# A change to a kernel

A Trainium2 kernel in raw Bass. Each change is traced through the code before it is run; then its result is given, and at the end why.

## The inputs

From the reference program:

~~~python
D_MODEL = 1024
BATCH = 1
SEQ = 1024
DEPTH = 2
DEC_BATCH = 1
DEC_SEQ = 64
PAST_LEN = 256
CHUNK = 64
MIX_W = D_MODEL
W_A = MIX_W // 2
W_B = MIX_W - W_A
HD_A = 64
N_HEADS_A = W_A // HD_A
N_KV_A = 2
N_IDX = 4
IDX_DIM = 64
MAX_TOPK = 256
HD_B = 128
N_HEADS_B = W_B // HD_B
Q_BLOCK = 128
ROPE_THETA = 10000.0
EPS = 1e-6
IDX_SCALE = (IDX_DIM ** -0.5) * (N_IDX ** -0.5)
IN_SIZES = (W_A, N_KV_A * HD_A, N_KV_A * HD_A, W_A,
            N_IDX * IDX_DIM, IDX_DIM, N_IDX,
            W_B, W_B, W_B, W_B)
IN_W = sum(IN_SIZES)
kernel_name = 'hymba_dsa_retention_stream_step'
_drawn_inputs = setup_inputs
def setup_inputs(seed: int = 0) -> dict:
    key = jax.random.key(seed)
    ks = jax.random.split(key, 16)
    f32 = jnp.float32
    D = D_MODEL
    return {
        'x_prompt': jax.random.normal(ks[0], (BATCH, SEQ, D), f32),
        'x_sample': jax.random.normal(ks[1], (DEC_BATCH, DEC_SEQ, D), f32),
        'cache_k_a': jax.random.normal(ks[2], (DEPTH, DEC_BATCH, PAST_LEN, N_KV_A, HD_A), f32),
        'cache_v_a': jax.random.normal(ks[3], (DEPTH, DEC_BATCH, PAST_LEN, N_KV_A, HD_A), f32),
        'cache_kidx_a': jax.random.normal(ks[4], (DEPTH, DEC_BATCH, PAST_LEN, IDX_DIM), f32),
        'state_s_b': 0.5 * jax.random.normal(ks[5], (DEPTH, DEC_BATCH, N_HEADS_B, HD_B, HD_B), f32),
        'c_prompt': jax.random.normal(ks[6], (BATCH, D), f32),
        'c_sample': jax.random.normal(ks[7], (DEC_BATCH, D), f32),
        'w_ada': 0.5 * (D ** -0.5) * jax.random.normal(ks[8], (DEPTH, D, 3 * D), f32),
        'b_ada': 0.02 * jax.random.normal(ks[9], (DEPTH, 3 * D), f32),
        'g_pre': 1.0 + 0.05 * jax.random.normal(ks[10], (DEPTH, D), f32),
        'w_in': (D ** -0.5) * jax.random.normal(ks[11], (DEPTH, D, IN_W), f32),
        'w_out': (MIX_W ** -0.5) * jax.random.normal(ks[12], (DEPTH, MIX_W, D), f32),
        'g_post': 1.0 + 0.05 * jax.random.normal(ks[13], (DEPTH, D), f32),
    }
def setup_inputs(seed=0):
    import zlib
    import numpy as np
    out = dict(_drawn_inputs(seed))
    spreads = {}
    factors = {}
    for name, (base, spread) in spreads.items():
        noise = np.random.default_rng([zlib.crc32(name.encode()), seed]).standard_normal(out[name].shape)
        drawn = base * np.exp(spread * noise) if base else spread * noise
        out[name] = __import__('jax').numpy.asarray(drawn.astype(out[name].dtype))
    for name, factor in factors.items():
        out[name] = (out[name] * factor).astype(out[name].dtype)
    return out
~~~

## The kernel

This version passes the check below. Parts that the changes do not touch are left out, as marked.

~~~python
from contextlib import ExitStack
import numpy as np
import concourse.bass as bass
from concourse import mybir
ALU = mybir.AluOpType
ACT = mybir.ActivationFunctionType
F32 = mybir.dt.float32
F32R = mybir.dt.float32r
BF16 = mybir.dt.bfloat16
I32 = mybir.dt.int32
P = 128
D = 1024
KT = D // P
DEPTH = 2
SEQ = 1024
DEC = 64
PAST = 256
PT_ = SEQ // P
NT = PT_ + 1
SAMPLE = PT_
CHUNK = 64
HD = 64
TURN_QUARTER = 2
QUARTERS = 4
NKV = 2
GROUP = 4
NHB = 4
TOPK = 256
# ... lines 29 to 35 left out
Q_A, K_A, V_A, G_A, Q_I, Q_B, G_END = 0, 512, 640, 768, 1280, 1604, 3652
KIND = ["idx"] + ["ret"] * NHB + ["gate"] + ["att"] * NKV + ["out"] * 2
WIDTH = [324] + [512] * 5 + [384] * 2 + [512] * 2
NCH = len(KIND)
STEPS = DEPTH * NCH * NT
RET0, GATE, ATT0, OUT0, OUT1 = 1, 5, 6, 8, 9
SAMPLE_KEYS = SEQ
KEY_BLOCKS = PT_ + PAST // P + 1
SAMPLE_BLOCK = KEY_BLOCKS - 1
NKEYS = KEY_BLOCKS * P
# ... lines 46 to 49 left out
COLUMN = {t: n for n, t in enumerate(ON_DVE + ON_ACT)}
# ... lines 51 to 53 left out
def step_of(l, c, t):
    return (l * NCH + c) * NT + t
def lct(g):
    return g // (NCH * NT), g // NT % NCH, g % NT
def kind(g):
    return KIND[lct(g)[1]] if 0 <= g < STEPS else None
# ... lines 60 to 62 left out
        if kind(g) in kinds:
# ... lines 64 to 68 left out
ATT = ordinals(("att",))
GATES = ordinals(("gate",))
HILO = ordinals(("idx", "att"))
# ... lines 72 to 132 left out
def has_cache_turn(i):
    return kind(i) in ("idx", "att") and lct(i)[2] == SAMPLE - 1
# ... lines 135 to 140 left out
def last_logit(g):
    n = valid_keys(lct(g)[2]) if kind(g) == "idx" else blocks_of(lct(g)[2])[1] * P
    last = GROUP - 1 if kind(g) == "idx" else heads_of(g) - 1
    if shared_part(g):
        return "l", g, last, 0
    return dots_unit(g, last, len(key_parts(n)) - 1)[0]
# ... lines 147 to 163 left out
def shared_part(g):
    if kind(g) != "att" or lct(g)[2] == SAMPLE:
        return None
    parts = att_parts(g)
    return len(parts) - 1 if parts[-1][1] <= 256 else None
def dots_unit(g, h, p):
    m = att_parts(g)[p][1] if kind(g) == "att" else 0
    if p == shared_part(g):
        return ("l", g, h % 2, p), m * (h // 2)
    return ("l", g, h, p), 0
# ... lines 174 to 179 left out
def dots_at(i, q):
# ... lines 181 to 186 left out
    if kind(g) == "att":
        parts = att_parts(g)
    elif kind(g) == "idx" and lct(g)[2] in SEARCHED:
        parts = key_parts(valid_keys(lct(g)[2]))
# ... lines 191 to 200 left out
    before = sum(n for k, n in ADA_QUOTA.items() if k < g)
# ... lines 202 to 209 left out
def weight_slice(g):
    C, t = g // NT, g % NT
# ... lines 212 to 221 left out
    turns, logits = ["vec"], []
# ... lines 223 to 255 left out
PART_AT = {part: n for n, part in enumerate((g, p) for g in ATT_STEPS for p in range(len(att_parts(g))))}
# ... lines 257 to 268 left out
    if kind(g) not in ("ret", "gate"):
# ... lines 270 to 288 left out
class Ring:
    def __init__(self, banks, at, full, taken):
        self.banks, self.at, self.full, self.taken = banks, at, full, taken
    def place(self, key):
        return self.at[key] % len(self.banks), self.at[key] // len(self.banks)
    def bank(self, key):
        return self.banks[self.place(key)[0]]
    def wait_free(self, eng, key):
        slot, turn = self.place(key)
        if turn:
            eng.wait_ge(self.taken[slot], turn)
    def wait_full(self, eng, key):
        slot, turn = self.place(key)
        eng.wait_ge(self.full[slot], turn + 1)
    def wait_taken(self, eng, key):
        slot, turn = self.place(key)
        eng.wait_ge(self.taken[slot], turn + 1)
    def filled(self, ins, key):
        ins.then_inc(self.full[self.place(key)[0]], 1)
    def take(self, ins, key):
        ins.then_inc(self.taken[self.place(key)[0]], 1)
class Stores:
    def __init__(self, sem):
        self.sem, self.issued = sem, 0
# ... lines 313 to 318 left out
def build(nc, x_prompt, x_sample, cache_k_a, cache_v_a, cache_kidx_a, state_s_b, c_prompt, c_sample,
# ... lines 320 to 323 left out
    with ExitStack() as ctx:
        def sb(name, shape, dt=F32):
            return ctx.enter_context(nc.sbuf_tensor(name, shape, dt))
        def sem(name):
            return ctx.enter_context(nc.semaphore(name))
        ret_dram = nc.dram_tensor("ret_dram", (NT, P, 512), F32, kind="Internal").ap()
        att_dram = nc.dram_tensor("att_dram", (NT, P, 512), F32, kind="Internal").ap()
        gates_dram = nc.dram_tensor("gates_dram", (NT, P, 512), F32, kind="Internal").ap()
        x_dram = nc.dram_tensor("x_dram", (NT, P, D), F32, kind="Internal").ap()
        h_hi = sb("h_hi", [P, KT, NT * P], F32R)
        h_lo = sb("h_lo", [P, KT, SEQ], F32R)
# ... lines 335 to 342 stand in the diff
        U = sb("U", [P, 6016])
        cos_b = sb("cos_b", [P, PT_, 64])
        sin_b = sb("sin_b", [P, PT_, 2, 64])
        ident = sb("ident", [P, P])
        causal = sb("causal", [P, P])
# ... lines 348 to 363 left out
        row_sum = sb("row_sum", [P, 3, GROUP])
        inv_sum = sb("inv_sum", [P, GROUP])
# ... lines 366 to 421 left out
        def mask(t):
            n = blocks_of(t)[1] * P // 2
            o = sum(blocks_of(u)[1] * P // 2 for u in range(t))
            return score[:, o:o + n].bitcast(BF16)
        def bank(name):
            return ctx.enter_context(nc.psum_tensor(name, [P, 512], F32))
        proj = [bank("proj0"), bank("proj1")]
        spare = bank("spare")
        out_bank = bank("out_bank")
        logit_banks = [bank("logit0"), bank("logit1")]
        ada_banks = proj + logit_banks
        turn_banks = [bank("turn0"), bank("turn1")]
# ... lines 434 to 456 left out
        w_hi_ready = sem("w_hi_ready")
        w_lo_ready = sem("w_lo_ready")
# ... lines 459 to 462 left out
        proj_taken = sem("proj_taken")
        low_copied = sem("low_copied")
        sample_summed = sem("sample_summed")
        rope_done = sem("rope_done")
# ... lines 467 to 472 stand in the diff
        logit_taken = [sem(f"logit_taken{n}") for n in range(RB)]
        att_full = [sem(f"att_full{n}") for n in range(3)]
        att_taken = [sem(f"att_taken{n}") for n in range(3)]
        relu_used = sem("relu_used")
# ... lines 477 to 504 left out
        turns = Ring(turn_banks, TURN_AT, turn_full, turn_taken)
        idx_turns = Ring([out_bank], IDX_TURN_AT, [idx_turned], [idx_turn_taken])
        logits = Ring(logit_banks, LOGIT_AT, logit_full, logit_taken)
        att_logits = Ring([*logit_banks, spare], ATT_LOGIT_AT, att_full, att_taken)
        def turns_of(g):
            return idx_turns if kind(g) == "idx" else turns
        def ada_row(n):
# ... lines 512 to 517 stand in the diff
            return P if t < SAMPLE else DEC
        def x_slot(n):
            return n % 3
        def x_before(n):
            return [m for m in range(n) if x_slot(m) == x_slot(n)]
# ... lines 523 to 538 left out
        def low_half(t, u):
            if t == SAMPLE:
                return h_hi[:, 4 * u:4 * u + 4, t * P + DEC:(t + 1) * P]
# ... lines 542 to 544 left out
        def out_ordinal(g):
            l = lct(g)[0]
            return 1 + (RET[g] + l * NKV * NT if g in RET else (l + 1) * NHB * NT + ATT[g])
        def keys_stored_before(g):
            return 16 * sum(1 for k in HILO if k < g and ROPE[k] % 2 == ROPE[g] % 2)
        def x_ordinal(l, t):
            return (l + 1) * NT + t
        def wait_keys_free(eng, g):
            n = HILO[g]
            last_use = n - n % NT - 2 if n % NT < SAMPLE else n - NT
            for m in {n - 2, last_use}:
                if m >= 0:
                    j = HILO_STEPS[m]
                    t = lct(j)[2]
                    if kind(j) == "att" or t in SEARCHED:
                        ring_of(j).wait_full(eng, last_logit(j))
# ... lines 561 to 565 left out
        def _(sp):
            def load_x(src_p, src_s, n, t):
                if t == SAMPLE:
                    sp.dma_start(xt(n)[0:DEC, :], src_s).then_inc(x_landed[x_slot(n)], 16)
# ... lines 570 to 575 left out
            def load_raw(n):
# ... lines 577 to 584 left out
                elif KIND[c] == "ret":
                    part = src[:, Q_B:G_END].rearrange("p (s h n) -> p s h n", s=4, h=NHB)
# ... lines 587 to 633 left out
            for i in range(-1, STEPS + 2):
# ... lines 635 to 644 left out
                if kind(i) in ("idx", "att"):
# ... lines 646 to 651 left out
                    else:
                        h = c - ATT0
                        dst = k_prompt[l, 0, t * P:(t + 1) * P, h, :] if t < SAMPLE else k_sample[l, 0, :, h, :]
                        blk = t if t < SAMPLE else SAMPLE_BLOCK
# ... lines 656 to 658 left out
                if kind(i + 1) in ("idx", "att") and lct(i + 1)[2] == 2:
                    l, c, t = lct(i + 1)
                    before = [k for k in range(i + 1) if has_cache_turn(k)]
                    if before:
                        turns.wait_full(sp, ("cache", before[-1]))
# ... lines 664 to 672 left out
                if kind(i + 1) == "ret" and lct(i + 1)[2] == 4:
                    l, c, _ = lct(i + 1)
                    if c > RET0:
                        sp.wait_ge(out_full, RET[i + 1] // NT * NT)
                        logits.wait_taken(sp, ("kv", step_of(l, c - 1, SAMPLE)))
                    else:
                        sp.wait_ge(h_lo_ready, hidden_half(l, SAMPLE, 1) + 1)
                    sp.dma_start(state_in, state_s_b[l, 0, c - RET0]).then_inc(state_landed, 16)
# ... lines 681 to 767 left out
        def _(pe):
            def ada(bank_, grp, k, src):
                at = 32 * ((grp + k) % 4)
# ... lines 771 to 777 left out
            def turn(key, pieces, ring=turns):
                ring.wait_free(pe, key)
                for n, piece in enumerate(pieces):
                    ins = nc.tensor.transpose(ring.bank(key)[:, n * P:(n + 1) * P], piece, ident[:])
                ring.filled(ins, key)
            def project(g, quarter):
                C = g // NT
                w = WIDTH[C % NCH]
# ... lines 786 to 796 left out
                for k in range(quarter * per, (quarter + 1) * per):
                    s = C * KT + k
                    pe.wait_ge(w_lo_ready, s + 1)
                    hi, lo = w_hi[:, s % WS, 0:w], w_lo[:, s % WS, 0:w]
                    out = proj[g % 2][:, 0:w]
                    tile = slice(t * P, (t + 1) * P)
# ... lines 803 to 808 left out
            def dot_keys(i, q):
                g, t = i - 1, lct(i - 1)[2]
                k0 = blocks_of(t)[0] * P
                parts = key_parts(valid_keys(t)) if kind(g) == "idx" else att_parts(g)
                heads = dots_at(i, q)
                ring = ring_of(g)
                if heads[0] == (0, 0) and lct(g)[1:] == (ATT0, 0):
                    for key in [k for k in LOGITS if k[1] < g][-RB:]:
                        logits.wait_taken(pe, key)
                    pe.wait_ge(ada_copied, len(ADA_GROUPS))
                if heads[0] == (0, 0) and lct(g)[1:] == (0, SEARCHED[0]) and lct(g)[0]:
                    for key in [k for k in ATT_LOGITS if k[1] < g][-3:]:
# ... lines 821 to 837 stand in the diff
                for p, (a, m) in enumerate(att_parts(g)):
                    if (p == len(att_parts(g)) - 1) != final:
                        continue
                    turn(("p", g, h, p), [probs[n % 4][:, a + b:a + b + P] for b in range(0, m, P)])
            def weigh_values(g):
                l, c, t = lct(g)
                first, nblk = blocks_of(t)
# ... lines 845 to 847 left out
                for p, (a, m) in enumerate(att_parts(g)):
                    for h in range(heads_of(g)):
                        turns.wait_taken(pe, ("p", g, h, p))
                    part = 2 * (PART_AT[g, p] % 2)
                    for b in range(m // P):
                        kb = a // P + b
                        v = values[:, c - ATT0, first + kb, :]
                        for pair in (0, 1):
                            p_ = probsT[part + pair][:, 0:heads_of(g) // 2, b * P:(b + 1) * P]
                            ins = nc.tensor.matmul(out_bank[HD * pair:HD * pair + HD, 0:P * heads_of(g) // 2], v, p_,
                                                   start=(kb == 0), stop=(kb == nblk - 1))
                    ins.then_inc(pv_done, 1)
            def turn_back(g):
                n = ATT[g]
                pe.wait_ge(gate_scaled, n + 1)
                turn(("o", g), [gate_in[:, n % 2, b * P:(b + 1) * P] for b in range(heads_of(g) // 2)])
            def middle(g, q):
                t = lct(g)[2]
                if q == 0 and (kind(g) == "idx" and t in SEARCHED or kind(g) == "att"):
                    turns_of(g).wait_taken(pe, ("q", g))
                    if t == SAMPLE:
                        turns.wait_taken(pe, ("cache", g - 1))
# ... lines 870 to 874 left out
                if kind(g) == "ret" and q == 1:
                    turns.wait_taken(pe, ("q", g))
                    qk = qkT[:, RET[g] % 3, :]
                    logits.wait_free(pe, ("att", g))
                    logits.filled(nc.tensor.matmul(logits.bank(("att", g))[:, 0:P], qk[:, P:2 * P], qk[:, 0:P],
                                                   start=True, stop=True), ("att", g))
# ... lines 881 to 892 left out
            def late(g):
# ... lines 894 to 898 left out
                logits.wait_taken(pe, ("att", g))
# ... lines 900 to 949 left out
            for i in range(-1, STEPS + 2):
                for q in range(QUARTERS):
# ... lines 952 to 974 left out
                    if q == TURN_QUARTER and kind(i) in ("idx", "ret", "att"):
                        pe.wait_ge(rope_done, ROPE[i] + 1)
                        src = turned[:, ROPE[i] % 2, :]
                        turn(("q", i), [src[:, 0:P], src[:, P:2 * P]] +
                             ([] if kind(i) == "ret" else
                              [src[:, 256:384]]), turns_of(i))
                    if q == TURN_QUARTER and has_cache_turn(i):
                        n = sum(1 for k in range(i + 1) if has_cache_turn(k))
                        pe.wait_ge(cache_landed, 32 * n)
                        turn(("cache", i), [cache_rows[:, b].rearrange("p s e -> p (s e)") for b in range(2)])
                for l, t in hidden_turns(i):
                    turn_hidden(l, t)
                if gate_spread(i):
                    l, s = gate_spread(i)
                    pe.wait_ge(mods_ready, 1)
                    for u in (0, 1):
                        key = ("gg", l, s, u)
                        turn(key, [post_gate[:, l, 4 * u + b, s:s + 1].to_broadcast([P, P]) for b in range(4)])
        @block.scalar
        def _(act):
# ... lines 995 to 1009 left out
            nc.scalar.activation(silu_c[:, :, 0:2].rearrange("p k s -> p s k"),
                                 turns.bank("vec")[:, 0:2 * KT].rearrange("p (s k) -> p s k", s=2), ACT.Silu)
            turns.take(nc.scalar.activation(vec[:, 0:nv_rows], turns.bank("vec")[:, 0:nv_rows], ACT.Copy), "vec")
# ... lines 1013 to 1018 left out
            def split_weights(s):
                n = RAW_AT[("w", s)]
                C = s // KT
                w = WIDTH[C % NCH]
# ... lines 1023 to 1028 stand in the diff
                    act.wait_ge(proj_done, step_of(l - 1, OUT1, t) + 1)
                for u in (0, 1):
                    turns.wait_taken(act, ("h", l, t, u))
                    nc.scalar.activation(high_half(t, u), by_slice(xn(l, t)[:, u * 512:(u + 1) * 512], t),
                                         ACT.Copy).then_inc(h_hi_ready, 1)
            def take_projection(g):
# ... lines 1035 to 1037 left out
                if kind(g - 1) == "idx" and kind(g) == "ret":
                    act.wait_ge(proj_taken, g)
                if t == SAMPLE:
# ... lines 1041 to 1043 left out
                    act.wait_ge(rope_done, sum(1 for k in ROPE if k < g))
                    nc.scalar.activation(sample_low[:, 0:w], src[DEC:P, 0:w], ACT.Copy).then_inc(low_copied, 1)
                    act.wait_ge(sample_summed, g // NT + 1)
                if kind(g) in ("idx", "ret", "att"):
# ... lines 1048 to 1053 left out
                if kind(g) == "idx":
                    if l and t == 1:
                        act.wait_ge(x_squared, 2 * NT * (l + 1))
                    if HILO[g] >= 4 and relus_through(g - 4):
                        act.wait_ge(relu_used, relus_through(g - 4))
                    if t == SAMPLE:
                        nc.scalar.activation(w_idx[0:DEC, t % 4, :], src[0:DEC, 320:324], ACT.Copy, scale=IDX_SCALE)
                        nc.scalar.activation(w_idx[DEC:P, t % 4, :], src[0:DEC, 320:324], ACT.Copy,
                                             scale=IDX_SCALE).then_inc(index_weights_ready, 1)
                    else:
                        nc.scalar.activation(w_idx[:, t % 4, :], src[:, 320:324], ACT.Copy,
                                             scale=IDX_SCALE).then_inc(index_weights_ready, 1)
                elif kind(g) == "ret":
                    r = RET[g]
                    if r >= 9 and t + NT * (c - RET0) >= 9:
                        act.wait_ge(ret_out, (r - 9) // 3 + 1)
                    elif t == 0 and c == RET0 and l:
# ... lines 1071 to 1073 left out
                    nc.scalar.activation(dst[:, 0:384], src[:, 0:384], ACT.Copy).then_inc(proj_taken, 1)
# ... lines 1075 to 1080 left out
                elif kind(g) == "att":
                    blk = t if t < SAMPLE else SAMPLE_BLOCK
                    nc.scalar.activation(values[:, c - ATT0, blk, :], src[:, 320:384], ACT.Copy)
                    nc.scalar.activation(dst[:, 0:320], src[:, 0:320], ACT.Copy).then_inc(proj_taken, 1)
                else:
                    half = c - OUT0
                    if half == 0:
# ... lines 1088 to 1094 left out
                    if g == STEPS - 1:
                        square(src[:], squares[:, t, 0, half:half + 1], last_squared, 1, square_dump)
                        nc.scalar.activation(dst, src[:], ACT.Copy).then_inc(proj_taken, 1)
                    else:
                        nc.scalar.activation(dst, src[:], ACT.Copy)
                        square(src[:], squares[:, t, 0, half:half + 1], proj_taken, g + 1, square_dump)
# ... lines 1101 to 1106 left out
            def take_turn(g):
                ring = turns_of(g)
                ring.wait_full(act, ("q", g))
                src = ring.bank(("q", g))
                if kind(g) == "ret":
# ... lines 1112 to 1114 left out
                    turns.take(nc.scalar.activation(qkT[:, r % 3, :], src[:, 0:256], ACT.Copy), ("q", g))
                    t = lct(g)[2]
                    which, h = 3 if t == SAMPLE else 2, lct(g)[1] - RET0
                    if r >= 2:
                        logits.wait_full(act, ("kv", RET_STEPS[r - 2]))
                    nc.scalar.activation(k_dec[:, r % 2, :], turned[:, ROPE[g] % 2, P:2 * P], ACT.Copy,
                                         scale=cols[:, which, h:h + 1]).then_inc(k_dec_ready, 1)
                    return
                t = lct(g)[2]
# ... lines 1124 to 1145 stand in the diff
                    key = ("p", g, h, p)
                    u = PART_AT[g, p]
                    turns.wait_full(act, key)
                    if u >= 2:
                        act.wait_ge(pv_done, u - 1)
                    turns.take(nc.scalar.activation(probsT[2 * (u % 2) + h % 2][:, h // 2, 0:m], turns.bank(key)[:, 0:m],
                                                    ACT.Copy), key)
            def copy_out(g):
                act.wait_ge(pv_done, PART_AT[g, len(att_parts(g)) - 1] + 1)
                if ATT[g]:
                    turns.wait_taken(act, ("o", ATT_STEPS[ATT[g] - 1]))
                w = P * heads_of(g) // 2
                nc.scalar.activation(out_T[:, 0:w], out_bank[:, 0:w], ACT.Copy).then_inc(out_taken, 1)
            def middle(g, q):
                t = lct(g)[2]
                if kind(g) == "idx":
                    for h, p in dots_at(g + 1, q):
# ... lines 1163 to 1168 left out
                        logits.take(nc.scalar.activation(relu[n % RELUS][:, 0:m], logits.bank(key)[:, 0:m], ACT.Relu), key)
# ... lines 1170 to 1175 left out
                if n is not None:
# ... lines 1177 to 1179 left out
                    if ATT[g] >= 3 and h == 0:
                        act.wait_ge(gate_scaled, ATT[g] - 2)
                    nc.scalar.activation(probs[n % 4][:, 0:w], probs[n % 4][:, 0:w], ACT.Exp,
                                         bias=neg_max[:, n % 4:n % 4 + 1], scale=ATT_SCALE,
                                         accum_out=row_sum[:, ATT[g] % 3, h:h + 1]).then_inc(probs_ready, 1)
# ... lines 1185 to 1201 left out
            def late(g):
                if kind(g) == "ret":
# ... lines 1204 to 1207 left out
                    nc.scalar.activation(o_raw[:, r % 6, :], out_bank[:, 0:P], ACT.Copy,
                                         scale=cols[:, 0, lct(g)[1] - RET0:lct(g)[1] - RET0 + 1]).then_inc(out_taken, 1)
            relu_count = [0]
            def copy_group(n):
                grp = FIRST_GROUPS[n]
                act.wait_ge(ada_used, KT * (n + 1))
                nc.scalar.activation(ada_rows[grp], ada_banks[grp][:], ACT.Copy).then_inc(ada_rows_ready, 1)
            def split_half(u):
                turns.wait_taken(act, ("h", 0, 0, u))
                nc.scalar.activation(high_half(0, u), by_slice(xn(0, 0)[:, u * 512:(u + 1) * 512], 0),
                                     ACT.Copy).then_inc(h_hi_ready, 1)
# ... lines 1219 to 1235 left out
            for i in range(-1, STEPS + 2):
# ... lines 1237 to 1241 left out
                for q in range(QUARTERS):
# ... lines 1243 to 1246 left out
                    if q == QUARTERS - 1 and mixed_turn(i):
                        l, t = mixed_turn(i)
                        act.wait_ge(proj_done, step_of(l, OUT0 - 1, t) + 1)
                        act.wait_ge(mixed_landed[0], 16 * (l * NT + t + 1))
                        nc.scalar.activation(high_half(t, 0), by_slice(mixed[0], t), ACT.Copy).then_inc(mix_hi_ready, 1)
                        key = ("mix", l, t, 1)
                        turns.wait_full(act, key)
                        nc.scalar.activation(high_half(t, 1), by_slice(turns.bank(key)[:], t),
                                             ACT.Copy).then_inc(mix_hi_ready, 1)
# ... lines 1256 to 1267 left out
                if i + 1 < STEPS and ada_group(i + 1) is not None:
# ... lines 1269 to 1274 left out
                    nc.scalar.activation(ada_row(n), spare[:], ACT.Copy).then_inc(ada_copied, 1)
# ... lines 1276 to 1303 left out
        def _(pool):
            def lower_weights(s):
                C = s // KT
# ... lines 1307 to 1309 left out
                nc.gpsimd.tensor_tensor(w_lo[:, s % WS, 0:w], w_raw[:, n % RAWS, 0:w],
                                        w_hi[:, s % WS, 0:w].bitcast(F32), ALU.subtract).then_inc(w_lo_ready, 1)
            def lower_hidden(l, t):
                for u in (0, 1):
                    pool.wait_ge(h_hi_ready, hidden_half(l, t, u) + 1)
                    nc.gpsimd.tensor_tensor(low_half(t, u), by_slice(xn(l, t)[:, u * 512:(u + 1) * 512], t),
                                            high_half(t, u).bitcast(F32), ALU.subtract).then_inc(h_lo_ready, 1)
            roots = [0]
            ret_units = []
            def take_roots(lo, hi):
                n = roots[0]
                pool.wait_ge(means_ready, n + 1)
                nc.gpsimd.tensor_tensor(rstd[:, n % 2, lo:hi], means[:, n % 2, lo:hi],
                                        minus_half[:].to_broadcast([P, hi - lo]), ALU.pow).then_inc(rstd_ready, 1)
# ... lines 1324 to 1399 left out
        def _(dve):
            done = [0]
            last = [None]
            def do(ins):
                ins.then_inc(dve_done, 1)
                done[0] += 1
                last[0] = (dve_done, done[0])
                return done[0]
# ... lines 1408 to 1410 left out
            def take(ring, ins, key):
                ring.take(ins, key)
                slot, turn = ring.place(key)
                last[0] = (ring.taken[slot], turn + 1)
# ... lines 1415 to 1433 left out
            def rope(g):
                l, c, t = lct(g)
                ro = ROPE[g]
                heads, half = (2, 64) if kind(g) == "ret" else (5, 32)
                w = heads * 2 * half
                at = t if t < SAMPLE else PAST // P
# ... lines 1440 to 1451 left out
                ins = nc.vector.tensor_tensor(by_sin[:, 0:w].rearrange("p (h s n) -> p h s n", s=2, n=half),
# ... lines 1453 to 1458 left out
                if ro >= 2:
                    turns_of(ROPE_STEPS[ro - 2]).wait_full(dve, ("q", ROPE_STEPS[ro - 2]))
# ... lines 1461 to 1468 left out
            def weigh_relus(g, q):
                t = lct(g)[2]
                dst = scores(t)
                parts = key_parts(valid_keys(t))
                for h, p in dots_at(g + 1, q):
# ... lines 1474 to 1481 left out
                    else:
                        dve.wait_ge(relu_used, weighed[p])
                        ins = nc.vector.scalar_tensor_tensor(acc, src, w, acc, ALU.mult, ALU.add)
# ... lines 1485 to 1521 left out
            def settle_bit(g):
# ... lines 1523 to 1525 left out
                for t in ON_ACT:
                    at, most = slice(COLUMN[t], COLUMN[t] + 1), float(valid_keys(t) - 2 * TOPK)
# ... lines 1528 to 1532 left out
                for t in ON_ACT:
                    at = slice(COLUMN[t], COLUMN[t] + 1)
                    if b == 0:
                        ins = nc.vector.tensor_scalar(cand[:, at], rej[:, at], 1 << 30, None, ALU.bitwise_xor)
                    else:
                        ins = nc.vector.scalar_tensor_tensor(cand[:, at], rej[:, at], bit >> 1, cand[:, at],
                                                             ALU.bitwise_xor, ALU.bitwise_xor)
                    signal(ins, bit_settled, tests_before(l, b, t) + 1)
            def settle_value(t):
                n = valid_keys(t)
                s, at = scores(t)[:, 0:n], cand[:, COLUMN[t]:COLUMN[t] + 1].bitcast(F32)
# ... lines 1544 to 1557 left out
            def finish_mask(t, sample_step):
                j = COLUMN[t]
                n = valid_keys(t)
                s, at = scores(t)[:, 0:n], cand[:, j:j + 1].bitcast(F32)
# ... lines 1562 to 1578 left out
            def retain(g):
# ... lines 1580 to 1585 left out
                logits.wait_full(dve, ("att", g))
                take(logits, nc.vector.scalar_tensor_tensor(attm[:, r % 2, :], logits.bank(("att", g))[:, 0:P],
                                                            cols[:, 1, h:h + 1], causal[:], ALU.mult, ALU.mult),
                     ("att", g))
# ... lines 1590 to 1593 left out
                else:
# ... lines 1595 to 1606 left out
                    ins = nc.vector.scalar_tensor_tensor(after, before, keep, kv, ALU.mult, ALU.add)
                take(logits, ins, ("kv", g))
            def measure_retained(g):
# ... lines 1610 to 1612 left out
                do(nc.vector.bn_stats(bn6[:, r % 6, :], o_raw[:, r % 6, :]))
                fence()
                do(nc.vector.bn_aggr(mean_var[:, r % 6, :], bn6[:, r % 6, :]))
# ... lines 1616 to 1620 left out
            def row_maxima(g, q):
                t = lct(g)[2]
                parts = att_parts(g)
                for h, p in maxima_at(g, q):
                    a, m = parts[p]
                    n = HEAD_AT[g, h]
                    key, at = dots_unit(g, h, p)
                    step = 1 - p if shared_part(g) and h >= 2 else p
# ... lines 1629 to 1635 left out
                    ins = nc.vector.tensor_tensor_reduce(
                        probs[n % 4][:, a:a + m], att_logits.bank(key)[:, at:at + m], mask(t)[:, a:a + m], 1.0,
                        row_max[:, n % 4, step - 1:step] if step else LOWEST, ALU.add, ALU.max, row_max[:, n % 4, step:step + 1])
                    if p != shared_part(g) or h >= 2:
                        take(att_logits, ins, key)
                    else:
                        do(ins)
                    if step == len(parts) - 1:
# ... lines 1644 to 1649 stand in the diff
                do(nc.vector.reciprocal(inv_sum[:, 0:heads], row_sum[:, n % 3, 0:heads]))
                dve.wait_ge(gate_landed[n % 2], 16 * sum(GROUP // heads_of(k) for k in ATT if ATT[k] % 2 == n % 2 and k <= g))
                fence()
                gate = gate_in[:, n % 2, 0:HD * heads].rearrange("p (h e) -> p h e", e=HD)
                signal(nc.vector.tensor_tensor(gate, gate, inv_sum[:, 0:heads].unsqueeze(2).to_broadcast([P, heads, HD]),
                                               ALU.mult), gate_scaled, n + 1)
            def finish_attention(g):
                n, w = ATT[g], HD * heads_of(g)
# ... lines 1658 to 1661 left out
                take(turns, nc.vector.tensor_tensor(att_out[:, n % 2, 0:w], turns.bank(("o", g))[:, 0:w], out_T[:, 0:w],
                                                    ALU.mult), ("o", g))
            def take_hidden(l, t, halves=(0, 1)):
# ... lines 1665 to 1671 left out
                for u in halves:
                    key = ("h", l, t, u)
                    turns.wait_full(dve, key)
                    for b in range(4):
                        k = 4 * u + b
                        ins = nc.vector.tensor_scalar(xn(l, t)[:, k * P:(k + 1) * P], turns.bank(key)[:, b * P:(b + 1) * P],
                                                      pre_scale[:, l, k, s:s + 1], pre_shift[:, l, k, s:s + 1],
                                                      ALU.mult, ALU.add)
                        if b < 3:
                            do(ins)
                    take(turns, ins, key)
            def lower_mixed(l, t):
                dve.wait_ge(mix_hi_ready, hidden_half(l, t, 0) + 1)
                signal(nc.vector.tensor_tensor(low_half(t, 0), by_slice(mixed[0], t), high_half(t, 0).bitcast(F32),
                                               ALU.subtract), mix_low_ready, l * NT + t + 1)
                key = ("mix", l, t, 1)
                dve.wait_ge(mix_hi_ready, hidden_half(l, t, 1) + 1)
                take(turns, nc.vector.tensor_tensor(low_half(t, 1), by_slice(turns.bank(key)[:], t),
                                                    high_half(t, 1).bitcast(F32), ALU.subtract), key)
            def sum_sample(g):
                w = WIDTH[g // NT % NCH]
# ... lines 1693 to 1695 left out
            def add_residual(l, t, unit, parts=(0, 1)):
# ... lines 1697 to 1699 left out
                if 0 in parts:
                    dve.wait_ge(proj_taken, step_of(l, OUT1, t) + 1)
# ... lines 1702 to 1749 left out
            def modulate_half(u):
                k = slice(4 * u, 4 * u + 4)
                dve.wait_ge(ada_turned, 2 * u + 2)
                for what, dst in ((0, pre_shift), (1, pre_scale)):
                    at = 16 * what + 8 * u
                    bias = column(0, 0)[:, what * KT + 4 * u:what * KT + 4 * u + 4, :].to_broadcast([P, 4, 2])
                    ins = nc.vector.tensor_tensor(dst[:, 0, k, :],
# ... lines 1757 to 1759 left out
                    else:
                        do(ins)
                fence()
                signal(nc.vector.scalar_tensor_tensor(pre_scale[:, 0, k, :], pre_scale[:, 0, k, :], 1.0,
                                                      column(0, 1)[:, k, :].to_broadcast([P, 4, 2]),
# ... lines 1765 to 1772 left out
            for i in range(-1, STEPS + 2):
# ... lines 1774 to 1781 left out
                for l, t in hidden_turns(i - 1):
                    if l and kind(i) != "idx":
                        take_hidden(l, t)
                if kind(i) != "idx":
# ... lines 1786 to 1789 left out
                half = len(passes_here) // 2
                if 0 <= j < STEPS and tested_bit(j) is not None:
                    settle_bit(j)
                for q in range(QUARTERS):
                    if q == 0 and kind(i) in ("idx", "ret", "att"):
                        rope(i)
                    if q == 0:
                        for n in kept + passes_here[:half]:
                            count_pass(n)
                    if q == 0 and last_residual(i):
                        add_residual(lct(i)[0] - 1, SAMPLE, unit)
                    if i >= 0 and kind(i) == "idx" and q < 2:
                        for l, t in hidden_turns(i - 1):
                            take_hidden(l, t, (q,))
                    if kind(j) == "idx":
# ... lines 1805 to 1810 stand in the diff
                        scale_gate(att_step(i, q, GATE_SLOT))
                    if att_step(i, q, BACK_SLOT) is not None:
                        finish_attention(att_step(i, q, BACK_SLOT))
                    if q == 2 and kind(i - 2) == "ret":
                        measure_retained(i - 2)
                if mixed_turn(i):
                    lower_mixed(*mixed_turn(i))
                if kind(i) == "idx":
                    take_group(i)
                behind = passes_here[half:]
# ... lines 1821 to 1833 left out
                if kind(j) in ("ret", "gate"):
                    if final_tile(j) is not None:
                        finish_mask(final_tile(j), i + 2 if lct(i + 2)[2] == SAMPLE else None)
                        if final_tile(j) == SEARCHED[0]:
                            for t in range(SEARCHED[0]):
                                do(nc.vector.memset(mask(t), 0.0))
                                fence()
                                do(nc.vector.memset(mask(t)[0:CHUNK, (t + 1) * P - CHUNK:(t + 1) * P], -BIG))
# ... lines 1842 to 1845 left out
def rope_tables(half):
    inv = np.float32(10000.0) ** (-np.arange(half, dtype=np.float32) * np.float32(2.0) / np.float32(2 * half))
    ang = np.arange(SEQ, dtype=np.float32)[:, None] * inv.astype(np.float32)[None, :]
    cos, sin = (f(ang).astype(np.float32) for f in (np.cos, np.sin))
    return [np.ascontiguousarray(cos.reshape(PT_, P, half).transpose(1, 0, 2)),
            np.ascontiguousarray(np.stack([-sin, sin], 1).reshape(PT_, P, 2, half).transpose(1, 0, 2, 3))]
# ... lines 1852 to 1883 left out
~~~

## The check

Each version is built for the chip and then run in the instruction-level simulator with its race detector on. The run must end, and the outputs must be finite and agree with the reference within bounds. A version can fail by a data race, a semaphore race, a deadlock, NaN or inf, wrong values, a read of memory that it has not written, or a refusal by the build. The simulator fills memory that was never written with NaN and refuses most reads of bytes that still belong to an earlier tile.

## Change 1, to the kernel above

~~~diff
--- before.py
+++ after.py
@@ -335,8 +335,9 @@
         w_hi = sb("w_hi", [P, WS, 512], F32R)
         w_lo = sb("w_lo", [P, WS, 512], F32R)
         w_raw = sb("w_raw", [P, RAWS, 512])
-        keys = sb("keys", [P, NKEYS])
-        queries = sb("queries", [P, 2, GROUP // 2, P])
+        keys_hi = sb("keys_hi", [P, NKEYS], F32R)
+        queries_hi = sb("queries_hi", [P, 2, GROUP // 2, P], F32R)
+        index_low = nc.alloc_sbuf_tensor_at("index_low", [P, P], F32R, offset=nc._sbuf_addr_for_side(None) + 816 * 4)
         probs_last = sb("probs_last", [P, 1024])
         probsT_more = sb("probsT_more", [P, 3072])
         score = sb("score", [P, SCORE_COLS])
@@ -467,6 +468,8 @@
         index_weights_ready = sem("index_weights_ready")
         turn_full = [sem(f"turn_full{n}") for n in range(RB)]
         turn_taken = [sem(f"turn_taken{n}") for n in range(RB)]
+        halves_high = sem("halves_high")
+        cache_high = sem("cache_high")
         idx_turned = sem("idx_turned")
         idx_turn_taken = sem("idx_turn_taken")
         logit_full = [sem(f"logit_full{n}") for n in range(RB)]
@@ -512,6 +515,16 @@
             return ada_row_idx if n in EARLY_GROUPS else ada_row_ret
         def ring_of(g):
             return att_logits if kind(g) == "att" else logits
+        def keys_lo(g, first, n):
+            base = KT if g in ATT else 0
+            held, slot = (w_hi, 1 + first) if first < 4 else (w_lo, first - 3) if first < PT_ else (w_hi, 5 + first - PT_)
+            return held[:, base + slot:base + slot + n, 384:512]
+        def queries_lo(g):
+            base = KT if g in ATT else 0
+            odd = ATT[g] % 2 if g in ATT else (lct(g)[2] + 1) % 2
+            if odd:
+                return [w_lo[:, base, 384:512] if g in ATT else index_low[:], w_lo[:, base + KT - 1, 384:512]]
+            return [w_lo[:, base + 5, 384:512], w_lo[:, base + 6, 384:512]]
         def hidden_half(l, t, u):
             return 2 * (l * NT + t) + u
         def tokens(t):
@@ -821,17 +834,30 @@
                         att_logits.wait_taken(pe, key)
                 for key in {dots_unit(g, h, p)[0]: None for h, p in heads}:
                     ring.wait_free(pe, key)
-                for h, p in heads:
-                    a, m = parts[p]
-                    rows_ = slice(HD * (h % 2), HD * (h % 2) + HD)
-                    key, at = dots_unit(g, h, p)
-                    pair = 0 if kind(g) == "att" and t == SAMPLE else h // 2
-                    for half in (0, 1):
-                        out_ = slice(HD * half, HD * half + HD)
-                        ins = nc.tensor.matmul(ring.bank(key)[out_, at:at + m], queries[rows_, HILO[g] % 2, pair, out_],
-                                               keys[rows_, k0 + a:k0 + a + m], start=True, stop=True)
-                    if p != shared_part(g) or h >= 2:
-                        ring.filled(ins, key)
+                for n in range(0, len(heads), 2):
+                    dot_split(g, heads[n:n + 2], parts, k0)
+            def dot_split(g, heads, parts, k0):
+                sample = lct(g)[2] == SAMPLE
+                packed = sample and kind(g) == "att"
+                ring = ring_of(g)
+                for term in range(3):
+                    for h, p in heads:
+                        a, m = parts[p]
+                        m = -(-m // P) * P
+                        rows_ = slice(HD * (h % 2), HD * (h % 2) + HD)
+                        key, at = dots_unit(g, h, p)
+                        pair = 0 if packed else h // 2
+                        q_hi = queries_hi[rows_, HILO[g] % 2, pair, :]
+                        q_lo = queries_lo(g)[1 if packed else pair][rows_]
+                        k_hi = keys_hi[rows_, k0 + a:k0 + a + m]
+                        k_lo = keys_lo(g, (k0 + a) // P, m // P)[rows_]
+                        out = ring.bank(key)[:, at:at + m]
+                        if term == 2:
+                            out = out.rearrange("p (b n) -> p b n", n=P)
+                        ins = nc.tensor.matmul(out, q_lo if term == 1 else q_hi, k_lo if term == 2 else k_hi,
+                                               start=(term == 0), stop=(term == 2))
+                        if term == 2 and (p != shared_part(g) or h >= 2):
+                            ring.filled(ins, key)
             def turn_probs(n, final):
                 g, h = head(n)
                 pe.wait_ge(probs_ready, n + 1)
@@ -1023,6 +1049,9 @@
                 act.wait_ge(raw_landed[n % RAWS], raw_value(n))
                 if C >= 2:
                     act.wait_ge(proj_done, (C - 1) * NT)
+                if C % NCH in (RET0 + 1, OUT1) and s % KT in (0, 1, 5):
+                    last_reader = step_of(C // NCH, C % NCH - 2, {0: SAMPLE - 2, 1: SAMPLE - 1, 5: SAMPLE}[s % KT])
+                    ring_of(last_reader).wait_full(act, last_logit(last_reader))
                 nc.scalar.activation(w_hi[:, s % WS, 0:w], w_raw[:, n % RAWS, 0:w], ACT.Copy).then_inc(w_hi_ready, 1)
             def split_hidden(l, t):
                 if l:
@@ -1124,22 +1153,23 @@
                 blk = t if t < SAMPLE else SAMPLE_BLOCK
                 wait_keys_free(act, g)
                 each = src[:, 0:256].rearrange("p (h n) -> p h n", n=P)
+                nc.scalar.activation(keys_hi[:, blk * P:(blk + 1) * P], src[:, 256:384], ACT.Copy)
                 if t < SAMPLE:
-                    nc.scalar.activation(queries[:, HILO[g] % 2], each, ACT.Copy)
+                    ins = nc.scalar.activation(queries_hi[:, HILO[g] % 2], each, ACT.Copy)
                 elif kind(g) == "idx":
-                    nc.scalar.activation(queries[:, HILO[g] % 2].rearrange("p h (c n) -> p h c n", n=DEC),
-                                         each[:, :, 0:DEC].unsqueeze(2).to_broadcast([P, 2, 2, DEC]), ACT.Copy)
+                    ins = nc.scalar.activation(queries_hi[:, HILO[g] % 2].rearrange("p h (c n) -> p h c n", n=DEC),
+                                               each[:, :, 0:DEC].unsqueeze(2).to_broadcast([P, 2, 2, DEC]), ACT.Copy)
                 else:
-                    nc.scalar.activation(queries[:, HILO[g] % 2, 0, :].rearrange("p (h n) -> p h n", n=DEC),
-                                         each[:, :, 0:DEC], ACT.Copy)
-                ring.take(nc.scalar.activation(keys[:, blk * P:(blk + 1) * P], src[:, 256:384], ACT.Copy), ("q", g))
+                    ins = nc.scalar.activation(queries_hi[:, HILO[g] % 2, 0, :].rearrange("p (h n) -> p h n", n=DEC),
+                                               each[:, :, 0:DEC], ACT.Copy)
+                ins.then_inc(halves_high, 1)
             def take_cache(g):
                 turns.wait_full(act, ("cache", g))
                 if HILO[g] >= NT:
                     j = HILO_STEPS[HILO[g] - NT + 1]
                     ring_of(j).wait_full(act, last_logit(j))
-                turns.take(nc.scalar.activation(keys[:, SAMPLE_KEYS:SAMPLE_KEYS + PAST],
-                                                turns.bank(("cache", g))[:, 0:PAST], ACT.Copy), ("cache", g))
+                src, at = turns.bank(("cache", g))[:, 0:PAST], slice(SAMPLE_KEYS, SAMPLE_KEYS + PAST)
+                nc.scalar.activation(keys_hi[:, at], src, ACT.Copy).then_inc(cache_high, 1)
             def take_probs(n):
                 g, h = head(n)
                 for p, (a, m) in enumerate(att_parts(g)):
@@ -1644,6 +1674,35 @@
                         fence()
                         signal(nc.vector.tensor_scalar(neg_max[:, n % 4:n % 4 + 1], row_max[:, n % 4, step:step + 1],
                                                        -ATT_SCALE, None, ALU.mult), neg_ready, n + 1)
+            def lower_turn(g):
+                t = lct(g)[2]
+                blk = t if t < SAMPLE else SAMPLE_BLOCK
+                src = turns_of(g).bank(("q", g))
+                each = src[:, 0:256].rearrange("p (h n) -> p h n", n=P)
+                high, low = queries_hi[:, HILO[g] % 2].bitcast(F32), queries_lo(g)
+                dve.wait_ge(halves_high, HILO[g] + 1)
+                do(nc.vector.tensor_tensor(keys_lo(g, blk, 1)[:, 0, :], src[:, 256:384],
+                                           keys_hi[:, blk * P:(blk + 1) * P].bitcast(F32), ALU.subtract))
+                if t < SAMPLE or kind(g) == "idx":
+                    n = P if t < SAMPLE else DEC
+                    for pair in (0, 1):
+                        for c in range(0, P, n):
+                            part = slice(c, c + n)
+                            ins = nc.vector.tensor_tensor(low[pair][:, part], each[:, pair, 0:n], high[:, pair, part],
+                                                          ALU.subtract)
+                            if (pair, c + n) != (1, P):
+                                do(ins)
+                else:
+                    ins = nc.vector.tensor_tensor(low[1].rearrange("p (h n) -> p h n", n=DEC),
+                                                  each[:, :, 0:DEC], high[:, 0, :].rearrange("p (h n) -> p h n", n=DEC),
+                                                  ALU.subtract)
+                take(turns_of(g), ins, ("q", g))
+            def lower_cache(g):
+                dve.wait_ge(cache_high, sum(1 for k in HILO if k <= g and has_cache_turn(k)))
+                take(turns, nc.vector.tensor_tensor(keys_lo(g, PT_, 2),
+                                                    turns.bank(("cache", g))[:, 0:PAST].rearrange("p (b n) -> p b n", n=P),
+                                                    keys_hi[:, SAMPLE_KEYS:SAMPLE_KEYS + PAST].bitcast(F32)
+                                                    .rearrange("p (b n) -> p b n", n=P), ALU.subtract), ("cache", g))
             def scale_gate(g):
                 n, heads = ATT[g], heads_of(g)
                 dve.wait_ge(probs_ready, heads_through(g))
@@ -1805,6 +1864,10 @@
                         weigh_relus(j, q)
                     if kind(j) == "ret" and q == 1:
                         retain(j)
+                    if q == TURN_QUARTER + 1 and kind(i) in ("idx", "att"):
+                        lower_turn(i)
+                        if has_cache_turn(i):
+                            lower_cache(i)
                     if kind(j) == "att":
                         row_maxima(j, q)
                     if att_step(i, q, GATE_SLOT) is not None:
~~~

### Trace

**1. Hunks in order.**
- 335: `keys` and `queries` become `keys_hi` and `queries_hi` (F32R, same shapes). `index_low` [P,128] is placed at the current SBUF address + 3264 bytes.
- 467: semaphores `halves_high`, `cache_high`.
- 512: `keys_lo`, `queries_lo` name columns 384:512 of `w_hi`/`w_lo` slots.
- 821: the dots become three F32R terms per head, at full 128-column output.
- 1023: `split_weights` waits on the last reader for slots 0, 1, 5 of chunks 2 and 9.
- 1124: ACT writes only high parts and increments `halves_high`/`cache_high`.
- 1644: DVE `lower_turn`/`lower_cache` write low parts and take the turn banks.
- 1805: DVE calls both at q = 3.

**2. Space and placement.** The replaced tensors keep their sizes: `NKEYS` = 11*128 = 1408 columns, queries 512. `index_low` adds no room of its own. The next allocation is `probs_last` (1024 columns), so it would cover `probs_last[:, 816:944]`. Does attention collide with it? Index dots run in chunk 0 up to step (1,0); attention starts in chunk 6. In layer 1 the first write is at step (10,0), ordered after PE's transpose of `("q", i)`, which follows PE's reads of the chunk 7 probabilities. Other views of `probs_last` (relu, ada rows) are in lines left out.

**3. Slots.** The slot arithmetic needs `WS` = 16; its line is left out. Then even chunks use slots 0-7 and odd chunks 8-15. Index has base 0, where chunk 0 weights have width 324. Attention has base 8: chunk 7 weights are 384 wide there. In chunk 6, slots 8-15 hold gate weights (512 wide), then chunk 7's. Can DVE overwrite gate weights still in use? The write at (6,0) waits `halves_high`, which follows ACT's read of PE's turn, which follows the gate projection on PE. MATMULs complete in program order. Closed. Layer 1 index: slots 0-7 last held 512-wide OUT0 weights; its projections precede the turn in the same way.

**4. Low keys.** Blocks 0-3 go to `w_hi` slots 1-4, blocks 4-7 to `w_lo` slots 1-4, blocks 8-10 to `w_hi` slots 5-7. A part starting at 0 with 512 columns reads slots 1-4; a part at 512 reads `w_lo` 1-4; sample reads first = 8, n = 3, slots 5-7. No range crosses a tensor if parts cut at 512. `key_parts` and `att_parts` are left out; the 512-column bank and the mapping agree with that cut.

**5. Low queries.** Even attention ordinals use `w_lo` slots 13, 14; odd use 8, 15. Index uses 5, 6 for odd t, and `index_low`, 7 for even t. None meets `w_lo` key slots 1-4 or 9-12. Sample attention reads entry `[1]`, and `lower_turn` writes `low[1]`. Index sample writes c = 0 and c = 64 for both pairs, so all 128 columns exist. Only the final (1,128) piece takes the bank; the others use `do`.

**6. Overwrite by wide weights.** For OUT1, C%10 = 9, the reader chunk is 7, with ATT = 9 + t (27 + t in layer 1). Slot 8 low is read by odd ordinals, t = 0, 2, 4, 6; sample t = 8 is odd but packed and reads only slot 15. The wait for s%8 = 0 is SAMPLE-2 = 6: exact. Slots 9-12 hold blocks 0-7, last used at t = 7: the wait at s%8 = 1 is SAMPLE-1. Slots 13-15 serve sample: the wait at 5. Waits at 1 and 5 cover 2-4 and 6-7 by ACT order. Pool's `w_lo` write follows `w_hi_ready`. For chunk 2 the reader is chunk 0; slot 0 is unused there, the rest is the same. Closed.

**7. Do those waits deadlock?** Sample dots of chunk 7 run at step (8,0), since `dot_keys` uses g = i-1. Slot 8's wait needs dots of step (7,7), slot 9's those of (7,8), slot 13's those of (8,0). The split schedule is left out. ACT already waits for `proj_done` of chunk C-2, so splits start near the end of that chunk; staggered thresholds fit one slot per step. No printed line closes a cycle.

**8. Reuse of buffers.** `wait_keys_free` waits for n-2 and the last key use. DVE's low writes follow through `halves_high`. Does `last_logit` still mean everything read? `filled` comes at term 2, and within a pair the last head is filled last; PE completes in order. `HILO[g] + 1` counts one increment per index/attention turn. `cache_high` counts one per cache turn.

**9. Who releases the bank.** ACT no longer takes `("q", g)`; DVE does. PE's `middle` waits `wait_taken(("q", g))`, so it sees both DVE's lows and, through `halves_high`, ACT's highs. ACT's `keys_hi` write is earlier in its FIFO than the incrementing query write. The ret branch still takes on ACT and returns before this code. Two engines incrementing one ring semaphore at different turns is safe because the next fill waits for the earlier take. PSUM collision: ACT finishes reading before DVE's wait passes, so the two do not read the bank together.

**10. Matmul legality and numbers.** Shapes: stationary 64x128, moving 64x m, m ≤ 512, output [128,m] in one bank. Term 2's output is viewed (b n) to match `k_lo` [64,b,128]. Index sample has 320 keys, rounded to 384; block 10 is fully written by `src[:, 256:384]` and its low part too. The surplus columns are not consumed at width 320. The order hi*hi, lo*hi, hi*lo omits only lo*lo, as small as fp32 rounding.

**11. Interleaved groups.** `start=True` clears bits over a whole bank and quadrants (the Trainium skill, PSUM page). Are two open groups in one bank? Heads 0 and 1 go to keys with h%2 = 0 and 1, or to separate keys. In the shared part, head 2 shares head 0's bank, but a pair (0,1) ends before pair (2,3) starts; head 0's finished data stays and only bits clear. Within a pair, different row tiles (h%2) also land in different banks. Only a list placing (0,p) next to (2,p) would break it; `dots_at` is mostly left out.

**12. DVE operands.** Each subtract has one PSUM input and one SBUF input and writes SBUF, all starting at partition 0. VectorE permits one PSUM tensor input.

**13. Deadlock through DVE at q = 3.** PE issues `turn(("q", i))` at q = 2. DVE waits at q = 3 for ACT's `take_turn(i)`, before `row_maxima(j, 3)`. If ACT awaited a maximum of q = 3 before taking the turn, a cycle would arise. ACT's position for `take_turn` is in lines 1256-1267, left out. For index steps `weigh_relus(j, q)` precedes the lowering, so ACT's relu reuse is served. Not closed, not shown broken.

**14. Weighing.** Every printed lifetime and count closes. The riskiest new access is OUT1's 512-wide write over low keys and queries; it is closed by `ring_of(last_reader).wait_full(act, last_logit(last_reader))` at slots 0, 1, 5. Remaining risks are the unseen ACT order (deadlock) and other views of `probs_last` at 816 (race). The forecast is a pass.

Verdict before the run: it passes the check (chance of passing: 72 in 100).

### Result

The version passed the check. It also gave the right result on a Trainium2 chip.

## Why change 1 passed

A near version failed with a data race:

~~~text
RaceCondition: Single-core race (core 0)
WRITE(w_lo) without proper synchronization with prior op READ(w_lo) which is PE instruction #2348, but this WRITE is only synchronized with PE instructions through #2335.
Prior Instruction I-4988 :  PE Matmult out=[dt.float32@spare_set:[[512, 128], [1, 512]]] in=[dt.float32r@keys_hi_set:[[1408, 64], [1, 512]], dt.float32r@w_lo_set+384:[[8192, 64], [1, 128]]] start_tensor_calc=False stop_tensor_calc=False tile_size=(64, 128) tile_position=(0, 0) 
[cut]
~~~

From that version to this one:

~~~diff
--- before.py
+++ after.py
@@ -517,9 +517,9 @@
             return att_logits if kind(g) == "att" else logits
         def keys_lo(g, first, n):
-            base = (g // NT) % 2 * KT
+            base = KT if g in ATT else 0
             held, slot = (w_hi, 1 + first) if first < 4 else (w_lo, first - 3) if first < PT_ else (w_hi, 5 + first - PT_)
             return held[:, base + slot:base + slot + n, 384:512]
         def queries_lo(g):
-            base = (g // NT) % 2 * KT
+            base = KT if g in ATT else 0
             odd = ATT[g] % 2 if g in ATT else (lct(g)[2] + 1) % 2
             if odd:
~~~

The place most easily broken is the lifetime of attention's low parts, parked in columns 384:512 of weight slots. The pass holds because `base = KT if g in ATT else 0` puts both attention chunks in slots 8 to 15 (taking `WS` as 16). Chunk 7's own weights there are 384 wide. The next 512-wide writer is OUT1 (chunk 9), and `if C % NCH in (RET0 + 1, OUT1)` makes its split wait for the last dots at `s % KT` of 0, 1 and 5, which are slots 8, 9 and 13.

The near version's `(g // NT) % 2 * KT` gave chunk 6 base 0. Slots 0 to 7 are refilled by chunk 8 (OUT0), 512 wide, which is not in that wait list. It has only `proj_done` for `(C - 1) * NT`, a count of projections, not of dots.

The message fits: the READ at `w_lo_set+384` is slot 0, column 384, which only `queries_lo` with base 0 for an odd attention ordinal names. Its output is `spare`, a bank of the attention ring, and the write is synchronised through #2335 while the read is #2348. The writing instruction is cut, so that it is Pool's `lower_weights` for OUT0 is likely. The deciding rule, that a write must be ordered after the prior read, comes from the message; the slot arithmetic comes from the code, with `WS` = 16 borne out by the message's row stride of 8192, which is 16 slots of 512.

The trace in hindsight. The forecast was right. Steps 3 and 6 decided it: base 8, 384-wide chunk 7 weights, and OUT1's waits. Neither checks chunk 8, the 512-wide writer without such a wait, so the near fault was not met.

Step 11 is false in "Only a list placing (0,p) next to (2,p) would break it": `h % 2` also puts heads 1 and 3 in one bank, so (1,p) beside (3,p) would too.

Steps 2, 3, 4, 7, 11 and 13 rest on left-out lines (other views, `WS`, part cuts, split schedule, `dots_at`, ACT's order); step 6 also takes Pool's wait from a left-out line. The pass settles the doubts on deadlock and on the views over `index_low` for this run.

To carry over. When data is parked in unused columns of a rotating weight buffer, list every later full-width writer of each slot and find its wait on the parked data's last reader; a wait that counts projections does not cover the dots issued after the last projection it counts.
